# A change to a kernel

A Trainium2 kernel in raw Bass. Each change is traced through the code before it is run; then its result is given, and at the end why.

## The inputs

From the reference program:

~~~python
D_MODEL = 1024
BATCH = 1
SEQ = 256
DEPTH = 2
CHUNK = 64
HEAD_DIM = 64
D_POOL = D_MODEL // 4
POOL_WINDOWS = (2, 4, 8, 16)
N_POOL_GROUPS = len(POOL_WINDOWS)
POOL_GROUP = D_POOL // N_POOL_GROUPS
D_CHUNK = 3 * D_MODEL // 8
N_CHUNK_HEADS = D_CHUNK // HEAD_DIM
LEFT_CHUNKS = 8
BAND = (LEFT_CHUNKS + 1) * CHUNK
REL_CLIP = 128
D_SB = D_MODEL - D_POOL - D_CHUNK
N_SB_HEADS = D_SB // HEAD_DIM
SB_BLOCK = 128
D_IN = D_POOL + 3 * D_CHUNK + 3 * D_SB
D_FF = ((8 * D_MODEL // 3 + 127) // 128) * 128
N_EXPERTS = 8
TOP_K = 2
D_FF_EXPERT = D_FF
N_DENSE = (DEPTH + 1) // 2
N_MOE = DEPTH // 2
ALPHA = (2.0 * DEPTH) ** 0.25
BETA = (8.0 * DEPTH) ** -0.25
LN_EPS = 1e-5
RMS_EPS = 1e-6
NEG_INF = -1e30
DEPTH_2 = 4
N_MIXERS = 3
ROT_DIM = HEAD_DIM // 4
ROPE_THETA = 500000.0
NORM_EPS = 1e-6
D_FF_2 = 4 * D_MODEL
DIFF_HEADS = D_MODEL // (2 * HEAD_DIM)
DIFF_QK_WIDTH = DIFF_HEADS * 2 * HEAD_DIM
DIFF_V_DIM = 2 * HEAD_DIM
DENSE_Q_BLOCK = 128
MOBA_BLOCK = 256
def setup_inputs(seed=0):
    out = dict(first_inputs(seed))
    for name, value in second_inputs(seed + 1).items():
        if name != "x":
            out[name + "_2"] = value
    return out
def setup_inputs(seed=0):
    import zlib
    import numpy as np
    out = dict(_drawn_inputs(seed))
    spreads = {}
    factors = {'pool_scale': 3.129,
     'mlp_norm_g_2': 3.296,
     'diff_lam_q2_2': 4.708,
     'diff_subln_g_2': 3.842,
     'swa_b_in_2': 26.092,
     'swa_sinks_2': 18.114,
     'final_norm_g_2': 7.827}
    for name, (base, spread) in spreads.items():
        noise = np.random.default_rng([zlib.crc32(name.encode()), seed]).standard_normal(out[name].shape)
        drawn = base * np.exp(spread * noise) if base else spread * noise
        out[name] = __import__('jax').numpy.asarray(drawn.astype(out[name].dtype))
    for name, factor in factors.items():
        out[name] = (out[name] * factor).astype(out[name].dtype)
    return out
~~~

## The kernel

This version passes the check below. Parts that the changes do not touch are left out, as marked.

~~~python
import math
from contextlib import ExitStack
import concourse.bass as bass
from concourse import mybir
F32 = mybir.dt.float32
F32R = mybir.dt.float32r
I32 = mybir.dt.int32
U32 = mybir.dt.uint32
ALU = mybir.AluOpType
ACT = mybir.ActivationFunctionType
AX = mybir.AxisListType
P = 128
S, D = 256, 1024
NT = S // P
KT = D // P
# ... lines 16 to 20 left out
ALPHA = 4.0 ** 0.25
LN_EPS, RMS_EPS, NORM_EPS = 1e-5, 1e-6, 1e-6
# ... lines 23 to 130 left out
def build(nc, A, out, bias_scratch):
    with ExitStack() as ctx:
# ... lines 133 to 142 left out
        x = sb("x", [P, NT, D])
        y = sb("y", [P, NT, D])
        gain = [sb(f"gain{i}", [P, D]) for i in range(3)]
# ... lines 146 to 157 left out
        mv = sb("mv", [P, NT, 2])
# ... lines 159 to 165 left out
        sq = sb("sq", [P, NT, 8])
# ... lines 167 to 207 left out
        with ExitStack() as moe_scope:
# ... lines 209 to 212 left out
            xn_hi = sb("xn_hi", [P, NT, D], F32R, scope=moe_scope)
            xn_lo = sb("xn_lo", [P, NT, D], F32R, scope=moe_scope)
# ... lines 215 to 219 left out
        bank = [ctx.enter_context(nc.psum_tensor(f"bank{i}", [P, 512], F32)) for i in range(8)]
# ... lines 221 to 249 left out
        nat_ready, first_ready = sem("natural_ready"), sem("first_half_natural")
# ... lines 251 to 255 left out
        x_summed, squared = sem("x_summed"), sem("squared")
# ... lines 257 to 370 left out
        def head_cols(l, j):
# ... lines 372 to 374 left out
            if k == DIFF:
                return j * HD, D + j * HD, 2 * D + (j // 2) * 2 * HD
            if k == MOBA:
                return j * HD, D + j * HD, 2 * D + j * HD
            return j * HD, D + (j // 8) * HD, D + 2 * HD + (j // 8) * HD
# ... lines 380 to 407 left out
        def _(sp):
            sp.dma_start(cst[:, 0:P], A["cst"][:, 0:P]).then_inc(ident_loaded, 16)
            def load_x(t, cols=slice(0, D)):
                sp.dma_start(x[:, t, cols], A["x"][0, t * P:(t + 1) * P, cols]).then_inc(
                    x_first[t] if cols.stop < D else x_loaded[t], 16)
            def load(u, src, k):
# ... lines 414 to 416 left out
                if u == 0:
                    for i in range(3):
                        sp.dma_start(place[:, i], src[:, i]).then_inc(first_loaded[i], 16)
                        if i == 0:
                            load_x(0, slice(512, D))
                    place, src = place[:, 3], src[:, 3]
                sp.dma_start(place, src).then_inc(loaded[u % NR], 16)
                if u == 0:
                    load_x(1, slice(0, 512))
# ... lines 426 to 494 left out
            load_x(0, slice(0, 512))
            for l in range(NL):
                for c, (col, width) in enumerate(CHUNKS[KIND[l]]):
                    units = PLAN.proj[l][c]
                    if l == 0 and c == 1:
                        load_cols(units[:1], w_in[l], col, width)
                        load_x(1, slice(512, D))
# ... lines 502 to 530 left out
            for i, (t, c) in enumerate(((0, slice(0, D)), (1, slice(0, 512)), (1, slice(512, D)))):
# ... lines 532 to 535 left out
        def _(pool):
# ... lines 537 to 554 left out
            def diff_norms(l):
                for h in range(8):
# ... lines 557 to 560 left out
                    scale = rstd[:, r % 8, 0:NT].rearrange("p t -> p t ()").broadcast_to([P, NT, P])
                    gains = subg[:, DIFF_SLOT[l]].rearrange("p c -> p () c").broadcast_to([P, NT, P])
                    link(pool.tensor_tensor(v, v, scale, ALU.mult))
# ... lines 564 to 566 left out
            def link(ins):
                chain[0] += 1
                ins.then_inc(pchain, 1)
                pool.wait_ge(pchain, chain[0])
# ... lines 571 to 591 left out
        def _(pe):
            def turn(q, t, parts=(0, 1)):
                if q not in (0, 5, 6):
                    pe.wait_ge(nat_ready, 2 * (2 * (q // 3) - (q % 3 == 0)) + t + 1)
                for kq in parts:
                    if q in (5, 6):
                        if kq == 0:
                            pe.wait_ge(first_ready, 2 * (q - 5) + t + 1)
                        else:
                            pe.wait_ge(nat_ready, 2 * (2 * (q // 3) - (q % 3 == 0)) + t + 1)
                    if q == 0:
                        if t == 0 and kq == 0:
                            pe.wait_ge(ident_loaded, 16)
                        elif t == 0:
# ... lines 606 to 644 left out
            def project_part(l, c, j, t):
# ... lines 646 to 648 left out
                for k in range(k1):
                    if t == 0 and u == 0 and k % 2 == 0:
                        pe.wait_ge(first_lo, k // 2 + 1)
                    elif t == 0 and u == 0:
                        split_ready(u, k // 2)
                    elif t == 0 and k % (k1 // 2) == 0:
# ... lines 655 to 661 left out
                elif t == NT - 1:
                    mm.then_inc(used[u % NR], 1)
            def project(l):
                def tile(c, t, j):
                    if l == 0 and c == 0 and t == 0:
                        pe.wait_ge(t_lo, (1, 2)[j])
                    elif l == 0 and c == 0:
                        pe.wait_ge(t_lo, (3, 4)[j])
                    elif c == 0 and j == 0:
# ... lines 671 to 758 left out
            def out_rows(l, n, t, parts=(0, 1)):
# ... lines 760 to 771 left out
                elif t == 0 and end:
                    mm.then_inc(acc_done, 1)
            def out_project(l):
# ... lines 775 to 782 left out
                elif KIND[l] in (MOBA, SWA):
# ... lines 784 to 805 left out
            def fold_last(l):
                hb, ng = GRP0[l] - NAT[KIND[l]], len(WIDTHS[KIND[l]])
                units = last_units(l)
                for t in range(NT):
                    for n, u in enumerate(units):
# ... lines 811 to 822 left out
                        elif end:
# ... lines 824 to 857 left out
            def step(l, s, units):
                t, all_units = s // 2, step_units(l, s)
                for j in units:
# ... lines 861 to 871 left out
                    elif t == 1:
# ... lines 873 to 879 left out
            def dense(l):
# ... lines 881 to 891 left out
                if k == HYB:
                    step(l, 3, (0, 1))
                    for g in range(1, n):
# ... lines 895 to 907 left out
                        elif g < n - 1:
# ... lines 909 to 1166 left out
            def soft_heads(l):
                kind = KIND[l]
                n, dv, og, late = NSOFT[kind], VW[kind], OGRP[kind], late_parts(l)
                for i in range(n + 4):
# ... lines 1171 to 1185 left out
                    elif i == 8 and kind != HYB:
# ... lines 1187 to 1277 left out
                              start=True, stop=True).then_inc(scored, 1)
            def stick_sums(l, p):
                pe.wait_ge(sp_ready, STICK0[l] // 2 + p + 1)
                if p == 0:
                    pe.wait_ge(proj_ev, EV0[l] + 6)
                for h in range(2):
                    if p:
                        pe.wait_ge(arg_ready, STICK0[l] + 2 * p + h - 1)
                    o, logs = bank[4 + h], stick_e(p)[:, h]
                    pe.matmul(o[:, 0:2 * P], tri, logs[:, 0:2 * P], start=True, stop=False, skip_group_check=True)
                    pe.matmul(o[:, P:2 * P], ones, logs[:, 2 * P:3 * P], start=False, stop=True,
                              skip_group_check=True)
                    pe.matmul(o[:, 2 * P:3 * P], tri, logs[:, 2 * P:3 * P], start=True,
                              stop=True).then_inc(c_done, 1)
            def stick_values(l, p):
                pe.wait_ge(w_ready, STICK0[l] // 2 + p + 1)
                for h in range(2):
                    values(l, stick_a(p)[:, h], HD, OGRP[HYB], 2 * p + h, stick_cols(2 * p + h)[2])
            for l in range(NL):
                if l == 0:
                    pe.wait_ge(zeros_ready, 1)
                    keep_on(7, 8)
                if l in (0, 2):
                    turn(3 * l, 0)
                if l == 2:
                    keep_on(3, 7)
                if l == 0:
                    keep_on(7, 4)
                project(l)
                soft_heads(l)
                out_project(l)
                if l == 1:
                    moe()
                else:
                    dense(l)
        @block.scalar
        def _(act):
            chain = [0]
            def link(ins):
                chain[0] += 1
                ins.then_inc(achain, 1)
                act.wait_ge(achain, chain[0])
            def hi(u, halves=None):
                if u >= NU:
                    return
                if u >= NH:
                    wait_used(act, u - NH)
                act.wait_ge(loaded[u % NR], u // NR * 16 + 16)
                if halves is None:
                    act.activation(whi[u % NH][:, :], raw[u % NR][:, :], ACT.Copy).then_inc(hi_ready[u % NR], 2)
                else:
                    for half in halves:
                        h = slice(half * 1024, (half + 1) * 1024)
                        act.activation(whi[u % NH][:, h], raw[u % NR][:, h], ACT.Copy).then_inc(hi_ready[u % NR], 1)
            def after(units):
                for u in units:
                    hi(u + NH)
            def turn(q, t, parts=(0, 1)):
                for kq in parts:
                    n = 2 * t + kq
                    act.wait_ge(turned, 4 * q + n + 1)
                    act.activation(xt_hi[:, 4 * kq:4 * kq + 4, t * P:(t + 1) * P],
                                   bank[n][:, :].rearrange("p (k s) -> p k s", k=4), ACT.Copy).then_inc(t_hi, 1)
            def turn_mixed(l, s):
                act.wait_ge(turned, 4 * (3 * l + 1) + s + 1)
                act.activation(mixed_cols(xt_hi, l, s), mixed_bank(l, s), ACT.Copy).then_inc(t_hi, 1)
            def high_of_tokens(t):
                act.activation(xn_hi[:, t], x[:, t], ACT.Copy).then_inc(xn_hi_ready, 1)
            def norms(units, q, rms):
                after(units[:-2])
                if q < 3 * NL:
                    turn(q, 0)
                after(units[-2:])
                if q == 3 * NL:
# ... lines 1352 to 1357 stand in the diff
                    turn(q, 1)
            def evacuate(l, c, t):
                if KIND[l] != SWA:
                    col, width = CHUNKS[KIND[l]][c]
                    act.wait_ge(proj_done, proj_at(l, c, t))
                    act.activation(h_of(l)[:, t, col:col + width], proj_bank(l, c, t)[:, 0:width],
                                   ACT.Copy).then_inc(proj_ev, 1)
            def project(l):
                for c in range(2):
                    evacuate(l, c, 0)
                for c in range(2 if KIND[l] == HYB else first_late(l)):
                    units = PLAN.proj[l][c]
                    first = 0 if KIND[l] == HYB and c == 1 else len(units) - 1
                    after(units[:first])
                    for t in range(int(c < 2), NT):
                        evacuate(l, c, t)
                    after(units[first:])
                if KIND[l] == HYB:
                    sticks(l)
            def sticks(l):
                third, fourth = PLAN.proj[l][2:4]
                def magnitudes(p):
                    act.wait_ge(z_read, HEAD0[l] + 2 * p + 2)
                    link(act.activation(stick_e(p), stick_z(p), ACT.Abs))
                    chain[0] += 1
                    act.activation(stick_e(p), stick_e(p), ACT.Exp, scale=-1.0).then_inc(achain, 1)
                def logs(p):
                    act.activation(stick_e(p), stick_e(p), ACT.Ln, bias=cst[:, C_ONECOL:C_ONECOL + 1]).then_inc(
                        sp_log, 1)
                copy_qk(l, 0)
                copy_qk(l, 2)
                after(third[:1])
                magnitudes(0)
                copy_qk(l, 4)
                evacuate(l, 2, 0)
                magnitudes(1)
                evacuate(l, 2, 1)
                magnitudes(2)
                if l == 0:
                    act.wait_ge(cst_loaded, 16)
                act.wait_ge(achain, chain[0])
                logs(0)
                for gp in range(2):
                    act.wait_ge(pool_done, 2 * l + gp + 1)
                    act.activation(pool_t[:, 2 * gp:2 * gp + 2, :],
                                   bank[gp][0:HD, :].rearrange("p (g s) -> p g s", g=2),
                                   ACT.Copy).then_inc(pool_copied, 1)
                logs(1)
                logs(2)
                after(third[1:])
                after(fourth[:1])
                for t in range(NT):
                    evacuate(l, 3, t)
                stick_weights(l, 0)
                stick_weights(l, 1)
                after(fourth[1:])
            def stick_weights(l, p):
                act.wait_ge(arg_ready, STICK0[l] + 2 * p + 2)
                act.activation(stick_a(p), stick_a(p), ACT.Exp).then_inc(w_ready, 1)
            def copy_qk(l, j):
                g = pairs_before(l, j)[0] if j else HEAD0[l] // 2
                act.wait_ge(qk_turned, g + 1)
                if g >= 4:
                    act.wait_ge(scored, 2 * g - 6)
                act.activation(qk[:, g % 4], turn_bank(l, j)[:, :], ACT.Copy).then_inc(qk_ready, 1)
            def soft_heads(l):
                kind = KIND[l]
                n = NSOFT[kind]
                for i in range(max(n + 3, late_parts(l) + 6)):
                    if i < n and i % 2 == 0:
                        copy_qk(l, NSTICK[kind] + i)
                    if i == n + 1 + (kind == HYB) and kind in (HYB, DIFF):
                        for s in range(2):
                            turn_mixed(l, s)
                    j = i - 2
                    if 0 <= j < n:
                        s = SOFT0[l] + j
                        act.wait_ge(z_read, HEAD0[l] + NSTICK[kind] + j + 1)
                        ins = act.activation(z[:, s % 4, 0:P], z[:, s % 4, 0:P], ACT.Exp, bias=nmx[:, 0, j:j + 1],
                                             scale=-1.0, accum_out=sums[:, 0, j:j + 1])
                        ins = act.activation(z[:, s % 4, P:3 * P], z[:, s % 4, P:3 * P], ACT.Exp,
                                             bias=nmx[:, 1, j:j + 1], scale=-1.0, accum_out=sums[:, 1, j:j + 1])
                        if kind == SWA:
                            ins = act.activation(esink[:, :, j], nmx[:, :, j], ACT.Exp, bias=sinks[:, j:j + 1])
# ... lines 1442 to 1445 left out
                    if 0 <= j < n and kind == DIFF:
                        s = SOFT0[l] + j
                        act.wait_ge(pt_done, s + 1)
                        act.activation(pt[:, s % 4], pt_bank(l, j)[:, 0:384], ACT.Copy).then_inc(pt_ready, 1)
# ... lines 1450 to 1458 left out
            def take_nat(l, g, t):
                act.wait_ge(nat_turned, NAT0[l] + 2 * g + t + 1)
                act.activation(nat_cols(h_hi, g, t), nat_bank(l, t)[:, :].rearrange("p (f s) -> p f s", s=P),
                               ACT.Copy).then_inc(nat_hi, 1)
# ... lines 1463 to 1467 left out
            def dense(l):
# ... lines 1469 to 1489 left out
                for g in range(NAT[k], n):
# ... lines 1491 to 1501 left out
                    else:
                        if g > NAT[k]:
                            act.wait_ge(h_mid, hb + g)
                        for f in range(4):
# ... lines 1506 to 1509 left out
                            act.activation(sg[:, f * S:(f + 1) * S], bank[f][:, S:2 * S],
                                           ACT.Copy).then_inc(column_copied, 1)
# ... lines 1512 to 1519 left out
                    act.activation(h_hi[:, g % 2, 0:w], h_f[:, 0:w], ACT.Copy).then_inc(hh_ready, 1)
# ... lines 1521 to 1523 left out
            def moe():
                def take_tokens(e, g):
                    act.wait_ge(gathered, e * 8 + (g + 1))
                    act.activation(tokens(e)[g // 4][:, 2 * (g % 4):2 * (g % 4) + 2, :],
                                   gather_bank(e, g)[:, :].rearrange("p (k s) -> p k s", k=2), ACT.Copy).then_inc(
                        gather_copied if e else first_even, 1)
                def take_perm(e):
                    act.wait_ge(perm_turned, e + 1)
                    act.activation(perm_t[:, e % 2], bank[3][:, :].rearrange("p (a s) -> p a s", a=2), ACT.Copy).then_inc(
# ... lines 1533 to 1547 left out
                def split_b(g):
                    act.wait_ge(turned_b, g + 1)
                    if g:
                        act.wait_ge(low_a, g)
                    if g >= 2:
                        wait_used(act, PLAN.down[1][g - 2][-1])
                    act.activation(e_hi[:, g % 2, 1, 0:width(g)], bank[2][:, 0:width(g)], ACT.Copy).then_inc(high_b, 1)
                    act.wait_ge(minus_b, g + 1)
                    act.activation(e_lo[:, g % 2, 1, 0:width(g)], bank[2][:, 0:width(g)], ACT.Copy).then_inc(low_b, 1)
                def high_of_a(g):
                    act.wait_ge(turned_a, g + 1)
                    act.activation(e_hi[:, g % 2, 0, 0:width(g)], bank[2][:, 0:width(g)], ACT.Copy).then_inc(high_a, 1)
                def give_result(e):
                    wait_used(act, PLAN.down[1][e * NG + NG - 1][-1])
                    r_hi, r_lo = results(e)
                    for b in range(4):
                        act.activation(r_hi[:, b // 2, b % 2 * 512:(b % 2 + 1) * 512], bank[4 + b][:, :],
                                       ACT.Copy).then_inc(ye_hi_ready, 1)
                    act.wait_ge(res_minus, e + 1)
                    for b in range(2):
                        act.activation(r_lo[:, 1, b * 512:(b + 1) * 512], bank[6 + b][:, :],
                                       ACT.Copy).then_inc(res_low_b, 1)
                gate, up, down = PLAN.gate[1], PLAN.up[1], PLAN.down[1]
                def between(e, i, place):
                    if i == 2 and place == 0:
                        take_perm(e)
                    g = gather_at(i, place)
                    if g is not None and e + 1 < N_EXP:
                        take_tokens(e + 1, g)
                act.wait_ge(gates, 1)
                act.activation(silu_warm[:], topf[:, 0, 3:4], ACT.Silu)
                for g in range(0, 8, 2):
                    take_tokens(0, g)
                silu_of_b(0)
                after(gate[0][:1])
                silu_of_a(0)
                after(gate[0][1:])
                after(up[0])
                for g in range(N_EXP * NG):
                    e, i = divmod(g, NG)
                    more = g + 1 < N_EXP * NG
                    if more:
                        split_b(g)
                        silu_of_b(g + 1)
                    if i == 1 and e:
                        after(down[g - 2])
                    if more:
                        if g:
                            after(gate[g + 1][:-1])
                        silu_of_a(g + 1)
                    high_of_a(g)
                    if more:
                        after(gate[g + 1][-1:] if g else gate[1])
                    between(e, i, 0)
                    if more:
                        after(up[g + 1])
                    between(e, i, 1)
                    if i == 0 and e:
                        give_result(e - 1)
                    if g == N_EXP * NG - 2:
                        after(down[g - 1][:1])
                        split_b(g + 1)
                        after(down[g - 1][1:])
                    elif g and (i or not e):
                        after(down[g - 1])
                    between(e, i, 2)
                give_result(N_EXP - 1)
            def setup():
                act.wait_ge(got["router"], 16)
                act.activation(router_hl[:, :, 0, :], router_w[:], ACT.Copy).then_inc(router_hi_s, 1)
                act.wait_ge(lam_dot, 1)
                act.activation(lam[:, 4:8], lam[:, 0:4], ACT.Exp).then_inc(lam_exp, 1)
                act.wait_ge(rope_arg, 1)
                act.activation(cos_sin[:], rope_f[:, 4:6], ACT.Sin).then_inc(rope_sin, 1)
            squares = [0]
            def square():
# ... lines 1624 to 1629 stand in the diff
                               accum_out=sq[:, t, 1:2]).then_inc(half_squared, 1)
            for l in range(NL):
                if l == 0:
                    for i in range(4):
                        if i < 2:
                            turn(0, 0, (i,))
                        act.wait_ge(first_loaded[i] if i < 3 else loaded[0], 16)
                        h = slice(i * 512, (i + 1) * 512)
                        act.activation(whi[0][:, h], raw[0][:, h], ACT.Copy).then_inc(
                            hi_ready[0] if i % 2 else first_hi, 1)
                    turn(0, 1, (0,))
                    for u in range(1, NH):
                        hi(u, (0, 1))
                    turn(0, 1, (1,))
                project(l)
                soft_heads(l)
                for s in (2, 3):
                    turn_mixed(l, s)
                if KIND[l] != HYB:
                    hi(PLAN.proj[l][-1][-1] + NH, (0, 1))
                norms(PLAN.out[l], 3 * l + 2, KIND[l] != HYB)
                if l == 1:
                    high_of_tokens(1)
                    act.wait_ge(gap, 1)
                    act.activation(topf[:, :, 4:5], topf[:, :, 3:4], ACT.Exp).then_inc(gap_exp, 1)
                    moe()
                    hi(PLAN.proj[2][0][0] - 1 + NH)
                    square_half(0, 1)
                    turn(6, 0)
                    square_half(1, 2)
                    turn(6, 1)
                else:
                    dense(l)
                    norms(last_units(l), 3 * l + 3, l >= 1)
        @block.vector
        def _(dve):
            chain = [0]
            asked = [0]
            gains_at = [0]
            def link(ins):
                chain[0] += 1
                ins.then_inc(dchain, 1)
                dve.wait_ge(dchain, chain[0])
            def lo(u, halves=None):
                if u >= NU:
                    return
                if halves is None:
                    dve.wait_ge(hi_ready[u % NR], u // NR * 2 + 2)
                    dve.tensor_tensor(wlo[u % NR][:, :], raw[u % NR][:, :], whi[u % NH][:, :].bitcast(F32),
                                      ALU.subtract).then_inc(lo_ready[u % NR], 2)
                else:
                    for half in halves:
                        h = slice(half * 1024, (half + 1) * 1024)
                        dve.wait_ge(hi_ready[u % NR], u // NR * 2 + half + 1)
                        dve.tensor_tensor(wlo[u % NR][:, h], raw[u % NR][:, h], whi[u % NH][:, h].bitcast(F32),
                                          ALU.subtract).then_inc(lo_ready[u % NR], 1)
            def after(units):
                for u in units:
                    lo(u + NH)
            def turn(q, t, parts=(0, 1)):
                for kq in parts:
                    n = 2 * t + kq
                    dve.wait_ge(t_hi, 4 * q + n + 1)
                    dve.tensor_tensor(xt_lo[:, 4 * kq:4 * kq + 4, t * P:(t + 1) * P],
                                      bank[n][:, :].rearrange("p (k s) -> p k s", k=4),
                                      xt_hi[:, 4 * kq:4 * kq + 4, t * P:(t + 1) * P].bitcast(F32),
                                      ALU.subtract).then_inc(t_lo, 1)
            def turn_mixed(l, s):
                dve.wait_ge(t_hi, 4 * (3 * l + 1) + s + 1)
                dve.tensor_tensor(mixed_cols(xt_lo, l, s), mixed_bank(l, s), mixed_cols(xt_hi, l, s).bitcast(F32),
                                  ALU.subtract).then_inc(t_lo, 1)
            def ask_root(src, scale, eps, w):
                r = asked[0]
                asked[0] += 1
                if r >= 8:
                    dve.wait_ge(root_ready, r - 7)
                dve.tensor_scalar(var[:, r % 8, 0:w], src, scale, eps, ALU.mult, ALU.add).then_inc(var_ready, 1)
                return r
            def root(r):
                dve.wait_ge(root_ready, r + 1)
                return rstd[:, r % 8]
# ... lines 1711 to 1715 left out
            def acc_ready(acc, t):
                if t == 0:
                    dve.wait_ge(acc_done, acc + 1 - (acc > 3))
                else:
                    wait_used(dve, LAST_UNIT[acc])
# ... lines 1721 to 1724 left out
            def all_natural(n):
                nat[0] += 2
                dve.wait_ge(nat_ready, nat[0])
                gain_done(n)
            def layer_norm_sums(acc, t):
                if acc == 2 and t == 1:
                    for half in range(2):
                        if half == 0:
                            dve.wait_ge(half_acc, 1)
                        else:
                            acc_ready(acc, t)
                        c = slice(half * 512, (half + 1) * 512)
                        link(dve.scalar_tensor_tensor(out=x[:, t, c], in0=x[:, t, c], scalar=ALPHA,
                                                      in1=bank[4 + 2 * t + half][:, :], op0=ALU.mult, op1=ALU.add))
                        ins = dve.bn_stats(stats[:, t, half], x[:, t, c])
                    link(ins)
                    link(dve.bn_aggr(mv[:, t], stats[:, t]))
                    return ask_root(mv[:, t, 1:2], 1.0, LN_EPS, 1)
                if acc != 3:
                    acc_ready(acc, t)
                    for half in range(2):
                        c = slice(half * 512, (half + 1) * 512)
                        ins = dve.scalar_tensor_tensor(out=x[:, t, c], in0=x[:, t, c], scalar=ALPHA,
                                                       in1=bank[4 + 2 * t + half][:, :], op0=ALU.mult, op1=ALU.add)
                    link(ins)
                for half in range(2):
                    ins = dve.bn_stats(stats[:, t, half], x[:, t, half * 512:(half + 1) * 512])
                link(ins)
                link(dve.bn_aggr(mv[:, t], stats[:, t]))
                return ask_root(mv[:, t, 1:2], 1.0, LN_EPS, 1)
            def layer_norm_end(asked_root, t, g, b, half_done=None):
                if half_done is not None:
                    for half in range(2):
                        c = slice(half * 512, (half + 1) * 512)
                        ins = dve.scalar_tensor_tensor(out=x[:, t, c], in0=x[:, t, c], scalar=mv[:, t, 0:1], in1=g[:, c],
                                                       op0=ALU.subtract, op1=ALU.mult)
                    link(ins)
                    r = root(asked_root)
                    dve.scalar_tensor_tensor(out=x[:, t, 0:512], in0=x[:, t, 0:512], scalar=r[:, 0:1], in1=b[:, 0:512],
                                             op0=ALU.mult, op1=ALU.add).then_inc(half_done, 1)
                    return dve.scalar_tensor_tensor(out=x[:, t, 512:D], in0=x[:, t, 512:D], scalar=r[:, 0:1],
                                                    in1=b[:, 512:D], op0=ALU.mult, op1=ALU.add)
                link(dve.scalar_tensor_tensor(out=x[:, t], in0=x[:, t], scalar=mv[:, t, 0:1], in1=g[:],
                                              op0=ALU.subtract, op1=ALU.mult))
                r = root(asked_root)
                return dve.scalar_tensor_tensor(out=x[:, t], in0=x[:, t], scalar=r[:, 0:1], in1=b[:],
                                                op0=ALU.mult, op1=ALU.add)
            def add(acc, t):
                acc_ready(acc, t)
                for half in range(2):
                    c = slice(half * 512, (half + 1) * 512)
                    ins = dve.tensor_tensor(x[:, t, c], x[:, t, c], bank[4 + 2 * t + half][:, :], ALU.add)
                return ins
            def rms_sum():
                link(dve.tensor_tensor_reduce(y[:, 0], x[:, 0], x[:, 0], 1.0, 0.0, ALU.mult, ALU.add, sq[:, 0, 0:1]))
                return ask_root(sq[:, 0, 0:1], 1.0 / D, NORM_EPS, 1)
            def rms_sum_of_second():
                dve.wait_ge(squared, squares[0])
                return ask_root(sq[:, 1, 0:1], 1.0 / D, NORM_EPS, 1)
            def rms_end(asked_root, t, g, done):
                r = root(asked_root)
                dve.scalar_tensor_tensor(out=y[:, t], in0=x[:, t], scalar=r[:, 0:1], in1=g[:], op0=ALU.mult,
                                         op1=ALU.mult).then_inc(done, 1)
            def last_norm(acc, g):
                c = slice(0, 512)
                dve.wait_ge(half_acc, 2)
                dve.tensor_tensor(x[:, 1, c], x[:, 1, c], bank[6][:, :], ALU.add).then_inc(half_summed, 1)
                c = slice(512, D)
                acc_ready(acc, 1)
                link(dve.tensor_tensor(x[:, 1, c], x[:, 1, c], bank[7][:, :], ALU.add))
                link(dve.tensor_tensor_reduce(y[:, 1, c], x[:, 1, c], x[:, 1, c], 1.0, D * NORM_EPS, ALU.mult, ALU.add,
                                              sq[:, 1, 0:1]))
                dve.wait_ge(half_squared, 3)
                r = asked[0]
                asked[0] += 1
                dve.tensor_scalar(var[:, r % 8, 0:1], sq[:, 1, 0:1], sq[:, 1, 1:2], 1.0 / D, ALU.add,
                                  ALU.mult).then_inc(var_ready, 1)
                r = root(r)
                for half in range(2):
                    c = slice(half * 512, (half + 1) * 512)
                    dve.scalar_tensor_tensor(out=y[:, 1, c], in0=x[:, 1, c], scalar=r[:, 0:1], in1=g[:, c],
                                             op0=ALU.mult, op1=ALU.mult).then_inc(y_done, 1)
            def norms(units, acc, q, rms):
                final = q == 3 * NL
                g = next_gain()
                if rms:
                    done = y_done if final else nat_ready
                    link(add(acc, 0))
                    rms_end(rms_sum(), 0, g, done)
                else:
                    b = next_gain()
                    layer_norm_end(layer_norm_sums(acc, 0), 0, g, b,
                                   first_ready if q == 5 else None).then_inc(nat_ready, 1)
                after(units[:-2] if rms else units[:1])
                if not final:
                    turn(q, 0)
                if q == 5:
                    layer_norm_end(layer_norm_sums(acc, 1), 1, g, b, first_ready).then_inc(nat_ready, 1)
                    all_natural(2)
                    low_of_tokens(0)
                    turn(q, 1)
                    return
                if not rms:
                    after(units[1:-2])
                if final:
                    last_norm(acc, g)
                elif rms:
                    squares[0] += 1
                    add(acc, 1).then_inc(x_summed, 1)
# ... lines 1834 to 1842 stand in the diff
                    turn(q, 1)
            def norms_of_experts():
                g, b, g2 = next_gain(), next_gain(), next_gain()
                def add_last(t):
                    e = N_EXP - 1
                    for half in range(2):
                        c = slice(half * 512, (half + 1) * 512)
                        dve.wait_ge(scattered, e * 4 + (2 * t + half + 1))
                        ins = dve.scalar_tensor_tensor(out=x[:, t, c], in0=bank[4 + 2 * t + half][:, :],
                                                       scalar=gw[:, t, e:e + 1], in1=x[:, t, c], op0=ALU.mult,
                                                       op1=ALU.add)
                    return ins
                def rms_root(t):
                    link(dve.tensor_tensor_reduce(y[:, t, 512:D], x[:, t, 512:D], x[:, t, 512:D], 1.0, D * NORM_EPS,
                                                  ALU.mult, ALU.add, sq[:, t, 0:1]))
                    dve.wait_ge(half_squared, t + 1)
                    r = asked[0]
                    asked[0] += 1
                    dve.tensor_scalar(var[:, r % 8, 0:1], sq[:, t, 0:1], sq[:, t, 1:2], 1.0 / D, ALU.add,
                                      ALU.mult).then_inc(var_ready, 1)
                    return r
                def scaled(asked_root, t):
                    r = root(asked_root)
                    for half, done in ((0, first_ready), (1, nat_ready)):
                        c = slice(half * 512, (half + 1) * 512)
                        dve.scalar_tensor_tensor(out=y[:, t, c], in0=x[:, t, c], scalar=r[:, 0:1], in1=g2[:, c],
                                                 op0=ALU.mult, op1=ALU.mult).then_inc(done, 1)
                link(add_last(0))
                link(layer_norm_end(layer_norm_sums(3, 0), 0, g, b, half_summed))
                scaled(rms_root(0), 0)
                ins = add_last(1)
                turn(6, 0)
                lo(PLAN.proj[2][0][0] - 2 + NH, (1,))
                link(ins)
                asked_root = layer_norm_sums(3, 1)
                link(layer_norm_end(asked_root, 1, g, b, half_summed))
                asked_root = rms_root(1)
                lo(PLAN.proj[2][0][0] - 1 + NH, (0,))
                scaled(asked_root, 1)
                lo(PLAN.proj[2][0][0] - 1 + NH, (1,))
                all_natural(3)
                turn(6, 1)
            squares = [0]
            def reverse_rel():
                dve.wait_ge(got["rel"], 16)
                dve.tensor_copy(rel_rev[:, 127:REVW], rel_in[:, REL - 1::-1]).then_inc(rel_done, 1)
                dve.tensor_copy(rel_rev[:, 0:127], rel_in[:, REL - 1:REL].broadcast_to([12, 127])).then_inc(rel_done, 1)
            def setup():
                dve.wait_ge(router_hi_s, 1)
                dve.tensor_tensor(router_hl[:, :, 1, :], router_w[:], router_hl[:, :, 0, :].bitcast(F32),
                                  ALU.subtract).then_inc(router_lo_s, 1)
                dve.tensor_scalar(minus[:], ident, -1.0, None, ALU.mult).then_inc(minus_ready, 1)
                dve.wait_ge(got["lam"], 64)
                for i in range(2):
                    for d in range(2):
                        ins = dve.tensor_tensor_reduce(lam_in[:, 2 * i, d], lam_in[:, 2 * i, d], lam_in[:, 2 * i + 1, d],
                                                       1.0, 0.0, ALU.mult, ALU.add, lam[:, 2 * i + d:2 * i + d + 1])
                ins.then_inc(lam_dot, 1)
                dve.wait_ge(got["pos"], 16)
                link(dve.tensor_copy(rope_f[:, 0, :, 0], pos_i[:]))
                for t in range(NT):
                    ins = dve.tensor_scalar(rope_f[:, 1, t], cst[:, C_INV:C_INV + 8], rope_f[:, 0, t, 0:1], None, ALU.mult)
                link(ins)
                link(dve.tensor_scalar(rope_k[:], rope_f[:, 1], 1.0 / (2 * math.pi), None, ALU.mult))
                link(dve.tensor_copy(rope_f[:, 2], rope_k[:]))
                link(dve.scalar_tensor_tensor(out=rope_f[:, 3], in0=rope_f[:, 2], scalar=-TWO_PI_1, in1=rope_f[:, 1],
                                              op0=ALU.mult, op1=ALU.add))
                link(dve.scalar_tensor_tensor(out=rope_f[:, 3], in0=rope_f[:, 2], scalar=-TWO_PI_2, in1=rope_f[:, 3],
                                              op0=ALU.mult, op1=ALU.add))
                link(dve.tensor_scalar(rope_f[:, 4], rope_f[:, 3], math.pi / 2, None, ALU.add))
                link(dve.tensor_scalar(rope_f[:, 1], rope_f[:, 4], math.pi, -2 * math.pi, ALU.is_gt, ALU.mult))
                link(dve.tensor_tensor(rope_f[:, 4], rope_f[:, 4], rope_f[:, 1], ALU.add))
                link(dve.tensor_scalar(rope_f[:, 4], rope_f[:, 4], PI_SAFE, -PI_SAFE, ALU.min, ALU.max))
                dve.tensor_scalar(rope_f[:, 5], rope_f[:, 3], PI_SAFE, -PI_SAFE, ALU.min, ALU.max).then_inc(rope_arg, 1)
# ... lines 1917 to 1944 left out
            def turn_pairs(l, part, evacuated):
# ... lines 1946 to 1949 left out
                if KIND[l] == SWA and part == 0:
                    link(ins)
                    keys = h_qkv[:, :, D:D + 2 * HD].rearrange("p t (g c) -> p t g c", c=HD)
# ... lines 1953 to 1956 left out
            def finish_group(l, order, soft):
# ... lines 1958 to 1970 left out
                else:
                    j0 -= NSTICK[kind]
                    j = slice(j0, j0 + og)
# ... lines 1974 to 1981 left out
                    if kind == DIFF:
# ... lines 1983 to 1985 left out
                        for t in range(NT):
                            ins = dve.tensor_tensor_reduce(o_tmp[:, t, 0], y[:, t, h * P:(h + 1) * P],
                                                           y[:, t, h * P:(h + 1) * P], 1.0, 0.0, ALU.mult, ALU.add,
                                                           sq[:, t, h:h + 1])
                        link(ins)
                        ask_root(sq[:, :, h], 1.0 / P, NORM_EPS, 2)
# ... lines 1992 to 1996 left out
            def soft_heads(l):
# ... lines 1998 to 2005 left out
                for i in range(n + 4):
# ... lines 2007 to 2010 left out
                    if i % 2 == 1 and i < n:
                        for j in (i - 1, i):
# ... lines 2013 to 2017 left out
                            for t, c in enumerate((slice(0, P), slice(P, 3 * P))):
# ... lines 2019 to 2090 left out
            def early_sums(l):
# ... lines 2092 to 2097 left out
                return ask_root(part_sq[:].rearrange("p t c -> p (t c)"), 1.0, RMS_EPS, 4)
# ... lines 2099 to 2101 left out
            def early_norms(g, asked_root):
                r = root(asked_root)
# ... lines 2104 to 2106 left out
            def late_norm(l, g):
                at, w = PARTS[2]
                for t in range(NT):
                    ins = dve.tensor_tensor_reduce(h_mix[:, t, at:at + w], y[:, t, at:at + w], y[:, t, at:at + w],
                                                   1.0 / w, 0.0, ALU.mult, ALU.add, sq[:, t, 2:3])
                link(ins)
                r = root(ask_root(sq[:, :, 2], 1.0, RMS_EPS, 2))
# ... lines 2114 to 2158 left out
            def moe():
# ... lines 2160 to 2186 left out
                def split_result(e):
                    r_hi, r_lo = results(e)
                    for b in range(2):
                        dve.wait_ge(ye_hi_ready, e * 4 + (b + 1))
                        c = slice(b * 512, (b + 1) * 512)
                        dve.tensor_tensor(r_lo[:, 0, c], bank[4 + b][:, :], r_hi[:, 0, c].bitcast(F32),
                                          ALU.subtract).then_inc(ye_lo_ready, 1)
                def add_result(e, t):
                    for half in range(2):
                        c = slice(half * 512, (half + 1) * 512)
# ... lines 2197 to 2216 left out
                for g in range(N_EXP * NG):
# ... lines 2218 to 2245 left out
                    if e == N_EXP - 1 and i == 2:
                        dve.wait_ge(added, 4 * N_EXP)
                        for t in range(NT):
                            ins = dve.scalar_tensor_tensor(out=x[:, t], in0=x[:, t], scalar=ALPHA, in1=y[:, t],
# ... lines 2250 to 2268 left out
            def dense(l):
# ... lines 2270 to 2295 left out
                for g in range(NAT[k], n):
# ... lines 2297 to 2303 left out
                    if k == HYB:
                        dve.wait_ge(act_done, hb + g + 1)
                        dve.wait_ge(up_done, hb + g + 1)
                        for i in range(len(up)):
                            c = slice(i * 512, (i + 1) * 512)
# ... lines 2309 to 2327 left out
            for l in range(NL):
                if l == 0:
                    dve.memset(minus[:].bitcast(F32), 0.0).then_inc(zeros_ready, 1)
                    for i in range(4):
# ... lines 2332 to 2334 left out
                        h = slice(i * 512, (i + 1) * 512)
# ... lines 2336 to 2397 left out
def kernel(**inputs):
# ... lines 2399 to 2406 left out
    out = nc.dram_tensor("out", (1, S, D), F32, kind="ExternalOutput").ap()
# ... lines 2408 to 2411 left out
~~~

## The check

Each version is built for the chip and then run in the instruction-level simulator with its race detector on. The run must end, and the outputs must be finite and agree with the reference within bounds. A version can fail by a data race, a semaphore race, a deadlock, NaN or inf, wrong values, a read of memory that it has not written, or a refusal by the build. The simulator fills memory that was never written with NaN and refuses most reads of bytes that still belong to an earlier tile. The race detector takes semaphore waits and drains, with what follows from them, as order. Queue order serves between TensorE's matmuls and transposes, except in the row-tile case below; on another engine it does not order a compute instruction's write after an earlier compute instruction's read, whatever the distance. It also counts as data races, when nothing orders them, two engines on one PSUM bank and 32-partition quadrant, reads included; two matmuls from different row tiles of one tiling mode into one bank and quadrant; and two Pool instructions in which different Q7 cores both read or both write the same 16 partitions, the cores being counted from each operand's start partition. A wait on an engine's compute instruction covers its earlier compute instructions. Most reads of SBUF or PSUM bytes last written under another tensor's name are refused, padding included.

## Change 1, to the kernel above

~~~diff
--- before.py
+++ after.py
@@ -1352,6 +1352,8 @@
                     square_half(1, 3)
                 elif rms:
                     square()
+                elif q < 5:
+                    centred_square()
                 if q == 5:
                     high_of_tokens(0)
                 if q < 3 * NL:
@@ -1624,6 +1626,13 @@
                 squares[0] += 1
                 act.wait_ge(x_summed, squares[0])
                 act.activation(y[:, 1], x[:, 1], ACT.Square, accum_out=sq[:, 1, 0:1]).then_inc(squared, 1)
+            def centred_square():
+                squares[0] += 1
+                act.wait_ge(x_summed, squares[0])
+                link(act.activation(y[:, 1], x[:, 1], ACT.Copy, accum_out=sq[:, 1, 1:2]))
+                link(act.activation(mv[:, 1, 0:1], sq[:, 1, 1:2], ACT.Copy, scale=-1.0 / D))
+                act.activation(y[:, 1], x[:, 1], ACT.Square, bias=mv[:, 1, 0:1],
+                               accum_out=sq[:, 1, 0:1]).then_inc(squared, 1)
             def square_half(t, n):
                 act.wait_ge(half_summed, n)
                 act.activation(y[:, t, 0:512], x[:, t, 0:512], ACT.Square,
@@ -1834,9 +1843,21 @@
                     after(units[-2:-1])
                     rms_end(rms_sum_of_second(), 1, g, done)
                 else:
-                    asked_root = layer_norm_sums(acc, 1)
+                    squares[0] += 1
+                    acc_ready(acc, 1)
+                    for half in range(2):
+                        c = slice(half * 512, (half + 1) * 512)
+                        ins = dve.scalar_tensor_tensor(out=x[:, 1, c], in0=x[:, 1, c], scalar=ALPHA,
+                                                       in1=bank[6 + half][:, :], op0=ALU.mult, op1=ALU.add)
+                    ins.then_inc(x_summed, 1)
                     after(units[-2:-1])
-                    layer_norm_end(asked_root, 1, g, b).then_inc(nat_ready, 1)
+                    dve.wait_ge(squared, squares[0])
+                    asked_root = ask_root(sq[:, 1, 0:1], 1.0 / D, LN_EPS, 1)
+                    link(dve.scalar_tensor_tensor(out=x[:, 1], in0=x[:, 1], scalar=mv[:, 1, 0:1], in1=g[:],
+                                                  op0=ALU.add, op1=ALU.mult))
+                    r = root(asked_root)
+                    dve.scalar_tensor_tensor(out=x[:, 1], in0=x[:, 1], scalar=r[:, 0:1], in1=b[:],
+                                             op0=ALU.mult, op1=ALU.add).then_inc(nat_ready, 1)
                 after(units[-1:])
                 if not final:
                     all_natural(1 if rms else 2)
~~~

### Trace

**Step 1. The diff.**
- Scalar `norms`: a new arm `elif q < 5: centred_square()`, reached when `rms` is false.
- New scalar `centred_square`: waits `x_summed`; reads `x[:, 1]`; writes `y[:, 1]` twice, `sq[:, 1, 1:2]`, `mv[:, 1, 0:1]` and `sq[:, 1, 0:1]`; uses `achain` twice and increments `squared`.
- Vector `norms`, non-rms arm: the bn_stats route is replaced by a sum over banks 6 and 7 that increments `x_summed`, a wait on `squared`, an `ask_root` on `sq[:, 1, 0:1]`, and an add-form centring with `mv[:, 1, 0:1]`.

**Step 2. Which calls take the new arms?** Scalar calls are `norms(PLAN.out[l], 3 * l + 2, KIND[l] != HYB)` and `norms(last_units(l), 3 * l + 3, l >= 1)`. For l = 0 these give q = 2 and q = 3. The kind is HYB for q = 2, since that layer takes the layer-norm route, and q = 3 passes `l >= 1`, which is False. For l = 1 the first call has q = 5, so `q < 5` is false, and the second is replaced by `moe()`. On Vector, q = 5 returns inside `if q == 5:` before the changed text. Both engines therefore enter for q = 2 and 3 only. The Vector calls to `norms` are left out; the printed branches agree with this reading.

**Step 3. Do the counters match?** Scalar `squares[0]` goes 1 at q = 2 and 2 at q = 3. Vector does `squares[0] += 1` in the same two places, and increments `x_summed` once each time through `ins.then_inc(x_summed, 1)`. The first rms layer afterwards has Scalar waiting for `x_summed` at 3. Vector's `add(acc, 1).then_inc(x_summed, 1)` is its third increment, and `rms_sum_of_second` waits `squared` at 3. The last norm uses `half_summed` and `half_squared`, so it touches neither counter. Each semaphore has one incrementing engine in the printed text. Whether a left-out line waits on `x_summed` with a literal cannot be seen. Vector's `squares = [0]` is bound later in the block's body than `norms`, but before the main loop runs, so the closure finds it.

**Step 4. Can the new pair of waits form a cycle?** Scalar at q = 2: `after(units[:-2])`, `turn(2, 0)`, `after(units[-2:])`, then wait `x_summed >= 1`. Vector: token tile 0, `after(units[:1])`, `turn(2, 0)`, `after(units[1:-2])`, `acc_ready(acc, 1)`, two sums, `x_summed` to 1, `after(units[-2:-1])`, wait `squared >= 1`.
The Vector lows before `x_summed` need highs of `units[:-2]`, which Scalar issues first. The low of `units[-2] + NH` needs a high issued before `centred_square`. Could Scalar's high of `units[-1] + NH` need a low that Vector holds back? Its raw slot was last used by unit `units[-1] + NH - NR`, which is at most `units[-2] + NH`. That low comes before the `squared` wait and is not held behind any later Scalar work. If NR is 1 it would come after `x_summed`, but still before Vector waits for Scalar. Its high would also already be issued. The accumulator wait depends on TensorE finishing its last unit, whose operands were split before this function. The rms arm has the same order of `after` calls around `square`, and the dependencies just listed close without leaning on that. For q = 3 the same walk applies with `last_units(0)`.

**Step 5. Is `x[:, 1]` ordered?** The two sums write columns 0:512 and 512:1024 from banks 6 and 7, identical to `bank[4 + 2 * t + half]` at t = 1. The increment hangs on the second instruction, and a wait on it covers the first. Scalar reads x after `x_summed`. Vector's next access follows `dve.wait_ge(squared, squares[0])`, so it is after both Scalar reads and, through Scalar's wait, after its own writes. The in-place centring is inside `link`, so the final scale reads completed bytes. `nat_ready` is still incremented by the last writer, and the number of increments is unchanged for `all_natural(2)`.

**Step 6. The statistic chain on Scalar.** Could the second activation read a stale accumulator? The Trainium skill's VectorE page warns that an accumulator output used by the next ScalarE op without a wait is read stale. Here the first Copy is `link(act.activation(...))`, which waits on `achain` before the next issue. The second is linked too, so the Square's bias is complete. The link after the Copy also orders the two writes of `y[:, 1]`. `chain[0]` grows by two per call, matching two increments, so the later bare `achain` waits in `sticks` remain exact.

**Step 7. `mv`, against Vector.** At q = 2 and 3, tile 0 writes and reads `mv[:, 0]`, other bytes. The `mv[:, 1, 0:1]` write at q = 3 must follow Vector's scalar read at q = 2. That read lies earlier in Vector's queue than the instruction incrementing `x_summed` to 2, so the wait covers it. At q = 5, `bn_aggr(mv[:, t])` with t = 1 overwrites bytes that Scalar read as a bias. The Square with that bias incremented `squared`, which Vector had already awaited.

**Step 8. `sq` and `y`.** `ask_root` reads `sq[:, 1, 0:1]` after `squared`. Its rewrite at q = 3 follows `x_summed` 2, which is later in Vector's queue. `late_norm` writes `sq[:, t, 2:3]`, a separate column. Are earlier readers of `y[:, 1]` finished at q = 2? `late_norm` reads it on Vector, before `x_summed`. Any TensorE use of mixed columns precedes the output matmuls awaited by `acc_ready(acc, 1)`, and Scalar inherits that wait. Head output written into y in layer 1 comes after Vector waited for `squared`. Uses of y inside the left-out part of `dense(0)` cannot be seen; the printed lines keep nothing there across the norms. All of `y[:, 1]` is written output here, so no unwritten bytes are read.

**Step 9. Root requests.** The removed `layer_norm_sums` also made one request of width 1. The new one stands later but still between tile 0's request and the next norm's, so ring numbers, widths and `root_ready` counts are unchanged. Slot reuse remains guarded by `root_ready, r - 7`.

**Step 10. Arithmetic.** The Copy sums x over 1024 elements; scaling by `-1.0 / D` gives minus the mean. Square of `x + bias` accumulates the centred sum; `1.0 / D` and `LN_EPS` give variance plus eps. Vector computes `(x + (-mean)) * g`, then `* rstd + b`, equal to the earlier subtract form. Centring first avoids cancellation.

**Step 11. Legality.** The operands are fp32 SBUF. The ScalarE page allows immediate scale, a `[128,1]` bias pointer and an accumulator output. Vector takes one PSUM tensor per sum. All operands start at partition 0. Whether the builder objects to an accumulator on Copy is not stated by the Trainium skill; the function is ordinary table data and should be accepted.

**Step 12. Weighing.** No fault was met. The riskiest new access is Scalar's write of `mv[:, 1, 0:1]` and of `y[:, 1]`, closed by `act.wait_ge(x_summed, squares[0])` on one side and `dve.wait_ge(squared, squares[0])` on the other. The residual doubt is in unseen waits on `x_summed` and unseen uses of y. The forecast is a pass.

Verdict before the run: it passes the check (chance of passing: 85 in 100).

### Result

The version passed the check. It also gave the right result on a Trainium2 chip.

## Why change 1 passed

A near version failed with a data race:

~~~text
RaceCondition: Single-core race (core 0)
READ(sq) without proper synchronization with prior op WRITE(sq) which is Activation instruction #81, but this READ is only synchronized with Activation instructions through #78.
Prior Instruction I-25310 : ACT Activation wait:S[x_summed]>=1 out=[dt.float32@y_set+1024:[[2048, 128], [1, 1024]], dt.float32@sq_set+9:[[16, 128], [1, 1]]] in=[dt.float32@x_set+1024:[[2048, 128], [1, 1024]], 0, 1, 0] func=ActivationFunctionType.Copy 
Current Instruction I-25311 : ACT Activation out=[dt.float32@mv_set+2:[[4, 128], [1, 1]]] in=[dt.float32@sq_set+9:[[16, 128], [1, 1]], 0, -0.0009765625, 0] func=ActivationFunctionType.Copy 
~~~

From that version to this one:

~~~diff
--- before.py
+++ after.py
@@ -1630,6 +1630,6 @@
                 squares[0] += 1
                 act.wait_ge(x_summed, squares[0])
-                act.activation(y[:, 1], x[:, 1], ACT.Copy, accum_out=sq[:, 1, 1:2])
-                act.activation(mv[:, 1, 0:1], sq[:, 1, 1:2], ACT.Copy, scale=-1.0 / D)
+                link(act.activation(y[:, 1], x[:, 1], ACT.Copy, accum_out=sq[:, 1, 1:2]))
+                link(act.activation(mv[:, 1, 0:1], sq[:, 1, 1:2], ACT.Copy, scale=-1.0 / D))
                 act.activation(y[:, 1], x[:, 1], ACT.Square, bias=mv[:, 1, 0:1],
                                accum_out=sq[:, 1, 0:1]).then_inc(squared, 1)
~~~

The easiest place to break is the three-activation chain in `centred_square`. The Copy's accumulator output `sq[:, 1, 1:2]` feeds the next activation, whose output `mv[:, 1, 0:1]` is the Square's bias. Queue order on Scalar does not cover such a read; that rule is in the check's text, and the VectorE page reports a ScalarE accumulator output read stale as the next op's `scale`. `link(...)` adds an `achain` increment and `act.wait_ge(achain, chain[0])` after each of the first two.

The near version lacked both links. Its message names the pair: I-25310 writes `sq_set+9`, which is t = 1 times 8 plus column 1, and I-25311 reads it while synchronized only through Activation instruction #78, not #81. The second link guards `mv_set+2` in the same way; that race is likely without it, but the message stops at the first.

Across engines, `act.wait_ge(x_summed, squares[0])` puts Scalar after the two sums. `dve.wait_ge(squared, squares[0])` puts Vector's use of `sq`, `mv` and `x[:, 1]` after the Square. Both counts are 1 at q = 2 and 2 at q = 3. The added negative mean matches the old subtraction.

The trace in hindsight. The forecast was right. Step 6 decided it: it asked whether the second activation could read a stale accumulator and closed that with the two links, the pair the near version's message concerns. Step 12 ranks the writes of `mv` and `y` as riskiest, yet their ordering inside Scalar rests on step 6. Steps 2, 3 and 8 leaned on left-out lines: the Vector calls to `norms`, possible literal waits on `x_summed`, and uses of `y` in `dense`. The pass settles those doubts for the checker, and the step 11 doubt about an accumulator on Copy for the build. The chip run gave the right result too.

To carry over. When a reduction moves to ScalarE as a chain of activations, check that each accumulator or bias value has a completion wait or an explicit drain between its writer and the next activation that reads it, and, where the waits use a chain counter, that it grows by the same amount.
